# A change to a kernel

A Trainium2 kernel in Tile. Each change is traced through the code before it is run; then its result is given, and at the end why.

## The inputs

From the reference program:

~~~python
D_MODEL = 1024
BATCH = 1
SEQ = 1024
DEPTH = 2
N_MIXERS = 2
N_DIFF = (DEPTH + 1) // 2
N_GLA = DEPTH // 2
DIFF_HEADS = 8
DIFF_HEAD_DIM = 64
DIFF_V_DIM = 2 * DIFF_HEAD_DIM
DIFF_WIDTH = DIFF_HEADS * 2 * DIFF_HEAD_DIM
ROPE_THETA = 10000.0
Q_BLOCK = 128
LAMBDA_INIT_STD = 0.1
GLA_HEADS = 4
GLA_KEY_DIM = D_MODEL // 2
GLA_VAL_DIM = D_MODEL
GLA_DK = GLA_KEY_DIM // GLA_HEADS
GLA_DV = GLA_VAL_DIM // GLA_HEADS
GLA_GATE_RANK = 16
GLA_GATE_TEMP = 16.0
GLA_CHUNK = 64
D_FF = 2816
CONV_WIDTH = 3
NORM_EPS = 1e-6
kernel_name = 'hybrid_diffattn_gla_convffn'
_drawn_inputs = setup_inputs
def setup_inputs(seed: int = 0) -> dict:
    key = jax.random.key(seed)
    ks = jax.random.split(key, 20)
    f32 = jnp.float32
    def w(k, shape, fan_in):
        return jax.random.normal(k, shape, f32) * (fan_in ** -0.5)
    def gain(k, shape):
        return 1.0 + 0.01 * jax.random.normal(k, shape, f32)
    return {
        'x': jax.random.normal(ks[0], (BATCH, SEQ, D_MODEL), f32),
        'norm_mix': gain(ks[1], (DEPTH, D_MODEL)),
        'norm_ffn': gain(ks[2], (DEPTH, D_MODEL)),
        'norm_final': gain(ks[3], (D_MODEL,)),
        'diff_w_qkv': w(ks[4], (N_DIFF, D_MODEL, 3 * DIFF_WIDTH), D_MODEL),
        'diff_w_o': w(ks[5], (N_DIFF, DIFF_WIDTH, D_MODEL), DIFF_WIDTH),
        'diff_lambda': LAMBDA_INIT_STD * jax.random.normal(ks[6], (N_DIFF, 4, DIFF_HEAD_DIM), f32),
        'diff_subln': gain(ks[7], (N_DIFF, DIFF_V_DIM)),
        'gla_w_in': w(ks[8], (N_GLA, D_MODEL, 2 * GLA_KEY_DIM + 2 * GLA_VAL_DIM), D_MODEL),
        'gla_w_a1': w(ks[9], (N_GLA, D_MODEL, GLA_GATE_RANK), D_MODEL),
        'gla_w_a2': w(ks[10], (N_GLA, GLA_GATE_RANK, GLA_KEY_DIM), GLA_GATE_RANK),
        'gla_b_a': 0.1 * jax.random.normal(ks[11], (N_GLA, GLA_KEY_DIM), f32),
        'gla_norm': gain(ks[12], (N_GLA, GLA_DV)),
        'gla_w_o': w(ks[13], (N_GLA, GLA_VAL_DIM, D_MODEL), GLA_VAL_DIM),
        'ffn_w_up': w(ks[14], (DEPTH, D_MODEL, 2 * D_FF), D_MODEL),
        'ffn_conv_w': w(ks[15], (DEPTH, CONV_WIDTH, 2 * D_FF), CONV_WIDTH),
        'ffn_conv_b': 0.01 * jax.random.normal(ks[16], (DEPTH, 2 * D_FF), f32),
        'ffn_w_down': w(ks[17], (DEPTH, D_FF, D_MODEL), D_FF),
    }
def setup_inputs(seed=0):
    import zlib
    import numpy as np
    out = dict(_drawn_inputs(seed))
    spreads = {}
    factors = {'norm_mix': 3.114,
     'norm_ffn': 5.679,
     'norm_final': 35.906,
     'diff_subln': 5.497,
     'gla_norm': 64.0,
     'ffn_conv_b': 5.743,
     'gla_b_a': 2.875}
    for name, (base, spread) in spreads.items():
        noise = np.random.default_rng([zlib.crc32(name.encode()), seed]).standard_normal(out[name].shape)
        drawn = base * np.exp(spread * noise) if base else spread * noise
        out[name] = __import__('jax').numpy.asarray(drawn.astype(out[name].dtype))
    for name, factor in factors.items():
        out[name] = (out[name] * factor).astype(out[name].dtype)
    return out
~~~

## The kernel

This version passes the check below. Parts that the changes do not touch are left out, as marked.

~~~python
# ... lines 1 to 5 stand in the diff
from concourse import mybir
from concourse._compat import with_exitstack
F32 = mybir.dt.float32
F32R = mybir.dt.float32r
I32 = mybir.dt.int32
AF = mybir.ActivationFunctionType
ALU = mybir.AluOpType
PSUM = bass.MemoryType.PSUM
DRAM = bass.MemoryType.DRAM
P = 128
D = 1024
T = 1024
NT = T // P
KT = D // P
EPS = 1e-6
HEADS = 8
# ... lines 22 to 24 left out
GH = 4
# ... lines 26 to 30 left out
FF = 2816
NF = FF // P
# ... lines 33 to 36 left out
def trunk(ctx, tc, x, norm_mix, norm_ffn, norm_final, wqk, wv, w_o, lam_in, subln,
# ... lines 38 to 40 left out
    const = ctx.enter_context(tc.tile_pool(name="const", bufs=1))
    wpool = ctx.enter_context(tc.tile_pool(name="wpool", bufs=2))
    small = ctx.enter_context(tc.tile_pool(name="small", bufs=4))
    slots = ctx.enter_context(tc.tile_pool(name="slots", bufs=1))
    psb = ctx.enter_context(tc.tile_pool(name="psb", bufs=2, space=PSUM))
    psm = ctx.enter_context(tc.tile_pool(name="psm", bufs=4, space=PSUM))
    dram = ctx.enter_context(tc.tile_pool(name="dram", bufs=1, space=DRAM))
# ... lines 48 to 54 left out
    XH = const.tile([P, KT, T], F32R, name="XH")
    XL = const.tile([P, KT, T], F32R, name="XL")
    o_scr = dram.tile([2 * HEADS, P, T], F32, name="o_scr")
    h_scr = dram.tile([NT, P, D], F32, name="h_scr")
    r_scr = dram.tile([2, NT, P, D], F32, name="r_scr")
    g_scr = dram.tile([2, NF, P, T], F32, name="g_scr")
    def f32(ap):
        return ap.bitcast(F32)
    def slot(i, name, dt=F32, shape=None):
        return slots.tile(shape or [P, 1024], dt, name=name, tag=f"s{i}")
    class Ring:
        def __init__(self, ids, dt=F32):
            self.ids, self.n, self.dt = ids, 0, dt
        def __call__(self, name, shape=None, dt=None):
            i = self.ids[self.n % len(self.ids)]
            self.n += 1
            return slot(i, name, dt or self.dt, shape)
    def mm_ps(name):
        return psm.tile([P, 512], F32, name=name, tag="mm")
    def big_ps(name):
        return psb.tile([P, 1024], F32, name=name, tag="big")
    last_load = []
    def staged(src):
        st = wpool.tile([P, 1024], F32, name="st", tag="st", bufs=3)
        last_load.append(nc.sync.dma_start(st, src))
        return st
    order, loaded = [], []
    def prefetch(eng_lo=None):
        while len(loaded) < 2 and order and order[0] is not None:
            s = order.pop(0)
            loaded.append((s, split_w(s, eng_lo)))
    def load_w(src, eng_lo=None):
        prefetch(eng_lo)
        s, w = loaded.pop(0)
        assert str(s) == str(src), (s, src)
        return w
    def split_w(src, eng_lo=None):
        st = staged(src)
        hi, lo = (wpool.tile([P, 1024], F32R, name="w" + z, tag="w" + z, bufs=2) for z in "hl")
# ... lines 94 to 109 stand in the diff
            mm3(ps, wh[:, k, :], wl[:, k, :], XH[:, k, half(hf)], XL[:, k, half(hf)],
                k == 0, k == KT - 1)
    def project_tok(ps, w2, t):
        for k in range(KT):
            wh, wl = (z.rearrange("p (k c) -> p k c", k=4) for z in w2[k // 4])
            tok = slice(t * P, (t + 1) * P)
            mm3(ps, XH[:, k, tok], XL[:, k, tok], wh[:, k % 4, :], wl[:, k % 4, :],
                k == 0, k == KT - 1)
    def half(hf):
# ... lines 119 to 131 stand in the diff
        ss = small.tile([P, 2], F32, name="ss2")
        for dh in range(2):
            nc.scalar.activation(hn[:, half(dh)], src[:, half(dh)], AF.Square, scale=D ** -0.5,
                                 accum_out=ss[:, dh:dh + 1])
        ms = small.tile([P, 1], F32, name="ms")
        nc.vector.scalar_tensor_tensor(ms, ss[:, 0:1], EPS, ss[:, 1:2], op0=ALU.add, op1=ALU.add)
        rs = small.tile([P, 1], F32, name="rs")
        nc.gpsimd.tensor_tensor(rs, ms, mhalf, op=ALU.pow)
        for dh in range(2):
            nc.vector.scalar_tensor_tensor(hn[:, half(dh)], src[:, half(dh)], rs, gain[:, half(dh)],
                                           op0=ALU.mult, op1=ALU.mult)
        return hn
    def norm_to_X(hn, t):
        for g in range(2):
            pt = mm_ps("pt")
            for j in range(4):
                k = 4 * g + j
                nc.tensor.transpose(pt[:, j * P:(j + 1) * P], hn[:, k * P:(k + 1) * P], ident)
            pv = pt.rearrange("p (a b) -> p a b", a=4)
            dst = (slice(None), slice(4 * g, 4 * g + 4), slice(t * P, (t + 1) * P))
            nc.scalar.copy(XH[dst], pv)
            nc.vector.tensor_tensor(XL[dst], pv, f32(XH[dst]), op=ALU.subtract)
    class Blocks:
        def __init__(self, layer):
            self.tmp = TMP[layer]
            self.s = {n: [[slot(S_SLOTS[layer][n][2 * z + i], f"{n}{z}{i}", F32R, [P, 2, 512]) for i in range(2)]
                          for z in range(2)] for n in ("S2", "S3", "S4")}
        def parts(self, n):
            if n in self.s:
                return [[(2 * i, z) for i, z in enumerate(p)] for p in self.s[n]]
            d, tok = {"A11": (0, 0), "A12": (4, 0), "A22": (4, 1), "S1": (0, 1)}[n]
            return [[(0, X[:, d:d + 4, half(tok)])] for X in (XH, XL)]
        def operand(self, n, z, k):
            views = self.parts(n)[z]
            first, v = views[k // 2 if len(views) == 2 else 0]
            return v[:, k - first, :]
        def put(self, n, src, t):
            pt = mm_ps("pt")
            for k in range(4):
                nc.tensor.transpose(pt[:, k * P:(k + 1) * P], src[:, k * P:(k + 1) * P], ident)
            pv = pt.rearrange("p (a b) -> p a b", a=4)
            tok = slice(t * P, (t + 1) * P)
            for (k, hi), (_, lo) in zip(*self.parts(n)):
# ... lines 175 to 196 stand in the diff
            norm_to_X(*waiting.pop(0))
    def split_rows(src, i):
        hl = slot(i, "hl", F32R, [P, 2, 512])
        nc.vector.tensor_copy(hl[:, 0, :], src)
        nc.vector.tensor_tensor(hl[:, 1, :], src, f32(hl[:, 0, :]), op=ALU.subtract)
        return hl
    def rstd_rows(hl, y, tmp, n):
        ss = mm_ps("ssp")
        nc.tensor.matmul(ss, lhsT=ones, rhs=hl[:, 0, :], start=True, stop=False)
        nc.tensor.matmul(ss, lhsT=ones, rhs=hl[:, 1, :], start=False, stop=True)
        nc.vector.tensor_scalar(tmp, ss, 1.0 / n, EPS, op0=ALU.mult, op1=ALU.add)
        nc.scalar.activation(y, tmp, AF.Ln)
        nc.scalar.activation(y, y, AF.Exp, scale=-0.5)
# ... lines 210 to 232 stand in the diff
               {"S2": (14, 15, 16, 17), "S3": (6, 7, 2, 21), "S4": (12, 13, 27, 11)})
    UP_W = ((0, 20, 10, 12, 13, 26, 6), (0, 4, 26, 10, 24, 25, 22))
    UP_T = (7, 23)
    UP_C = ((8, 9, 7), (8, 9, 23))
    UP_U = ((4, 3, 5), (19, 3, 20))
    UP_R = ((1, 21), (1, 5))
    UP_R2 = ((2,), (18,))
    RES2 = ((14, 15, 16, 17, 18, 19, 22, 11), (14, 15, 16, 17, 6, 7, 2, 12))
    DOWN = (((0, 20, 10, 12), (13, 26, 6, 25), (24, 23, 27, 2), (1, 21, 8, 9)),
            ((0, 4, 26, 10), (24, 25, 22, 21), (13, 27, 11, 18), (1, 5, 8, 9)))
    class OutProjection:
        def __init__(self, layer, w_out, base, res_src):
            self.layer = layer
# ... lines 246 to 251 stand in the diff
                self.g[k] = slot(ih, "gh", F32R), slot(il, "gl", F32R)
# ... lines 253 to 301 stand in the diff
        def start(self):
            self.fetch(0)
            r1 = self.raw[0][0]
            self.block(0, "B11", r1[:, half(0)])
            self.block(0, "B21", r1[:, half(1)])
        def fetch(self, f):
            raw = self.raw[f] = [wpool.tile([P, 1024], F32, name="st", tag="st", bufs=3) for _ in range(3 if f else 2)]
            nc.sync.dma_start(raw[0], wup[self.layer, f])
            nc.sync.dma_start(raw[1], wup[self.layer, NF + f])
        def block(self, f, n, src):
            i, places = self.n % 11, UP_W[self.layer]
            self.n += 1
            tag = "w" + "hl"[(i - 7) % 2]
            w = (slot(places[i], f"uw{i}", F32R) if i < 7 else
                 wpool.tile([P, 1024], F32R, name=tag, tag=tag, bufs=2))
            nc.scalar.copy(w[:, half(0)], src)
            nc.gpsimd.tensor_tensor(w[:, half(1)], src, f32(w[:, half(0)]), op=ALU.subtract)
            self.w[f, n] = w
        def sums(self, f):
            if not f:
                self.raw[0].append(slot(UP_T[self.layer], "ut"))
            r1, r2, t = self.raw[f]
            one, two, sub = half(0), half(1), ALU.subtract
            nc.vector.tensor_tensor(t[:, one], r2[:, two], r1[:, one], op=sub)
            nc.vector.tensor_tensor(t[:, two], r2[:, one], t[:, one], op=sub)
            nc.vector.tensor_tensor(r2[:, two], r2[:, one], r2[:, two], op=sub)
            if f:
                self.block(f, "B11", r1[:, one])
                self.block(f, "B21", r1[:, two])
            self.block(f, "T2", t[:, two])
            nc.vector.tensor_tensor(t[:, two], r1[:, two], t[:, two], op=sub)
            self.block(f, "T3", r2[:, two])
        def others(self, f):
            _, r2, t = self.raw.pop(f)
# ... lines 336 to 355 stand in the diff
            product(x, f, "A11", "B11", True)
            nc.scalar.copy(rv[:, one], x)
            if f:
                third(f - 1)
            product(y, f, "A12", "B21", True)
            nc.vector.tensor_tensor(cg[:, one], y, rv[:, one], op=ALU.add)
            U[f] = x, rv, cg, cu
        def middle(f):
            x, rv, cg, cu = U[f]
            z = big_ps("ps_z")[:, one]
            U[f] += z,
            r2 = r2_ring("r2")[:, one]
            product(x, f, "S2", "T2", False)
            nc.scalar.copy(rv[:, two], x)
            product(z, f, "S3", "T3", True)
            product(x, f, "S1", "T1", False)
            nc.scalar.copy(r2, x)
            nc.vector.tensor_tensor(cu[:, two], z, r2, op=ALU.add)
        def third(f):
            x, _, _, cu, _ = U[f]
            product(x, f, "S4", "B22", False)
            nc.scalar.copy(cu[:, one], x)
        def end(f):
            _, rv, cg, cu, z = U.pop(f)
            product(z, f, "A22", "T4", False)
            nc.vector.tensor_tensor(cg[:, two], z, rv[:, two], op=ALU.add)
            b, a = u_ring("b"), u_ring("a")
            for u, c, n in ((b, cu, NF + f), (a, cg, f)):
                nc.scalar.activation(u, c, AF.Identity, bias=cv[:, n, 3:4], scale=cv[:, n, 2:3])
                nc.vector.scalar_tensor_tensor(u[:, 1:], c[:, :T - 1], cv[:, n, 1:2], u[:, 1:],
                                               op0=ALU.mult, op1=ALU.add)
                nc.vector.scalar_tensor_tensor(u[:, 2:], c[:, :T - 2], cv[:, n, 0:1], u[:, 2:],
                                               op0=ALU.mult, op1=ALU.add)
            nc.scalar.activation(a, a, AF.Silu)
            nc.vector.tensor_tensor(a, a, b, op=ALU.mult)
            nc.sync.dma_start(g_scr[layer, f], a)
        up.sums(0)
        up.others(0)
        up.fetch(1)
        for f in range(NF):
# ... lines 396 to 401 stand in the diff
            if f + 1 < NF:
                up.others(f + 1)
            if f + 2 < NF:
                up.fetch(f + 2)
        third(NF - 1)
        end(NF - 1)
        if order:
            order.pop(0)
        res, pairs = [], {}
# ... lines 411 to 427 stand in the diff
                    down(f)
            for t in range(NT):
                accumulate_tile(res, t, [pairs[f] for f in fs])
        for f in range(NF - 3, NF):
            if f not in pairs:
                down(f)
        gain = load_gain(gain_src)
        prefetch()
        hn_ring = Ring(HN[layer])
        for t in range(NT):
            accumulate_tile(res, t, [pairs[f] for f in range(NF - 3, NF)])
            flush(1)
            last = layer == 1 and t == NT - 1
            after(t, (norm_halves if last else norm_scale)(res[t], hn_ring("hn"), gain), res)
    temps = Ring([8, 10])
    def rope_stack_units(h, st, parts=False):
        roped, vt = [temps("qr"), temps("kr")], temps("vt")
        sh = slot(12, "sh")
        QL = slot(9 + 2 * (h % 2), "ql", F32R)
        QH = [slot(4 * (h % 2) + m, f"qh{m}", F32R) for m in range(2)]
        KS = [slot(4 * (h % 2) + 2 + m, f"ks{m}", F32R) for m in range(2)]
        vh, vl = (slot(18 + i, "v" + "hl"[i], F32R) for i in range(2))
        st[h] = QH, QL, KS, vh, vl
        W = {}
        lo, up = slice(0, 64), slice(64, 128)
        def rope(s, hf):
            ps = mm_ps("psq")
# ... lines 455 to 458 left out
            nc.vector.tensor_tensor(r, ps, st["cos"][:, cols], op=ALU.mult)
            nc.gpsimd.tensor_tensor(sh[:, cols], sh[:, cols], st["sin"][:, cols], op=ALU.mult)
            nc.gpsimd.tensor_tensor(r, r, sh[:, cols], op=ALU.add)
        def dma(dst, src):
            nc.sync.dma_start(f32(dst), f32(src))
        def stack_q():
            nc.scalar.copy(QH[0], roped[0])
            nc.gpsimd.tensor_tensor(QL, roped[0], f32(QH[0]), op=ALU.subtract)
            dma(QH[1][up], QH[0][up])
            dma(QH[1][lo], QH[0][up])
            dma(QH[0][up], QH[0][lo])
        def stack_k():
            kl = slot(12, "kl", F32R)
            nc.scalar.copy(KS[0], roped[1])
            nc.gpsimd.tensor_tensor(kl, roped[1], f32(KS[0]), op=ALU.subtract)
            dma(KS[1][up], KS[0][up])
            dma(KS[1][lo], kl[up])
            dma(KS[0][up], kl[lo])
        def value(hf):
            ps = mm_ps("psv")
            project_T(ps, W[2], hf)
            nc.scalar.copy(vt[:, half(hf)], ps)
        def value_T():
            for g in range(2):
                ps = mm_ps("psw")
# ... lines 484 to 486 left out
                nc.vector.tensor_tensor(vl[:, half(g)], ps, f32(vh[:, half(g)]), op=ALU.subtract)
        def load(s):
            W[s] = load_w((wqk[2 * h], wqk[2 * h + 1], wv[h])[s], nc.vector if h == 0 else None)
        if parts:
            return load, rope, stack_q, stack_k, value, value_T
        return [lambda: (load(0), rope(0, 0)), lambda: rope(0, 1),
# ... lines 493 to 496 left out
        for name, i, src in (("cos", 20, cos_t), ("sin", 21, sin_t), ("mask", 22, causal)):
# ... lines 498 to 514 left out
    def attention(st, proj, value_T):
# ... lines 516 to 519 left out
        def scores(h, i):
            w = (i + 1) * P
            QH, QL, KS, _, _ = st[h]
            qt = slice(i * P, (i + 1) * P)
            rc = small.tile([P, 2], F32, name="rc")
            sums = small.tile([P, 2], F32, name="sums")
            places = (p_place(h, i),) if w <= 512 else (p_place(h, i), 25)
# ... lines 527 to 541 left out
            for m in range(2):
# ... lines 543 to 547 left out
                nc.scalar.activation(pm[:, :w], pm[:, :w], AF.Exp, bias=nmax, scale=-1.0,
                                     accum_out=sums[:, m:m + 1])
# ... lines 550 to 557 left out
        def transposes(h, i, a):
# ... lines 559 to 561 left out
            for j0 in range(0, i + 1, 4):
# ... lines 563 to 567 left out
                ah, al = (z[:, :n, b * P:(b + 1) * P] for z in aT[h, g][j0 // 4])
# ... lines 569 to 571 left out
        def values(h, g):
            if g % 2 == 0:
                oT[h] = mm_ps("oT")
            o = oT[h][:, (g % 2) * 256:(g % 2) * 256 + 256]
            vh, vl = st[h][3:]
            nj = 2 * g + 2
            for j in range(nj):
                ah, al = aT[h, g][j // 4]
                q0 = P if j == nj - 1 else 0
                js = slice(j * P, (j + 1) * P)
                mm3(o[:, q0:], vh[:, js], vl[:, js], ah[:, j % 4, q0:], al[:, j % 4, q0:],
# ... lines 583 to 585 left out
        def finish(h, hf):
            o = oT[h]
            a = slot(13, "sq", F32, [P, 2, 512])
            nc.scalar.activation(a[:, 0, :], o, AF.Square)
            on = slot(27, "on")[:, :512]
            nc.scalar.mul(on, o, st["sub"])
            hl = split_rows(a[:, 0, :], 26)
            def rest():
                y = a[:, 1, :]
                rstd_rows(hl, y, a[:, 0, :], P)
                nc.vector.tensor_tensor(y, on, y, op=ALU.mult)
                if h == HEADS - 1:
                    proj.put(h, half(hf), y)
                else:
                    nc.sync.dma_start(o_scr[h, :, half(hf)], y)
            later.append(rest)
        pend, later = [], []
        def drain():
            while pend:
                h, i, a = pend.pop(0)
# ... lines 606 to 608 left out
        for h in range(HEADS):
            units = rope_stack_units(h + 1, st) if h + 1 < HEADS else proj.first_units()
            next_v = units.pop() if h + 1 < HEADS else None
            for i in range(NT):
                a = scores(h, i)
                for _ in range((UNITS, UNITS_FIRST, UNITS_LAST)[0 if 0 < h < HEADS - 1 else 1 if h == 0 else 2][i]):
                    if units:
                        units.pop(0)()
                while later:
                    later.pop(0)()
                drain()
                if i == 0 and value_T is not None:
                    value_T()
                pend.append((h, i, a))
            for u in units:
                u()
                while later:
# ... lines 626 to 633 stand in the diff
        st0 = wpool.tile([P, 1024], F32, name="st", tag="st", bufs=3).bitcast(I32)
        mv = st0[:, :len(LEVELS) * P].rearrange("p (a b) -> p a b", a=len(LEVELS))
        nc.sync.dma_start(mv, lvl_mask)
        nc.gpsimd.tensor_copy(masks, mv)
        gn = const.tile([P, 2], F32, name="gn")
        nc.sync.dma_start(gn, gnorm)
        ba = const.tile([P, GH], F32, name="ba")
        nc.sync.dma_start(ba, gba)
        a2s = wpool.tile([P, 1024], F32, name="st", tag="st", bufs=3)[:, :GH * DK]
        for i in range(P // 16):
            nc.sync.dma_start(a2s[16 * i:16 * i + 16], ga2)
        a2 = slot(25, "a2", F32R)[:, :GH * DK]
        nc.vector.tensor_copy(a2, a2s)
        nc.vector.tensor_tensor(a2[64:128], a2s[64:128], f32(a2[64:128]), op=ALU.subtract)
        z1 = slot(22, "z1", F32R)
        q, k, b, vs, sr, fac = {}, {}, {}, {}, {}, {}
        d_ring = Ring([8, 9, 10, 11])
        def gates():
            st = wpool.tile([P, 1024], F32, name="st", tag="st", bufs=3)
            a1f = st[:, :KT * 16].rearrange("p (k c) -> p k c", k=KT)
            nc.sync.dma_start(a1f, ga1)
            a1 = wpool.tile([P, 1024], F32R, name="wh", tag="wh", bufs=2).rearrange("p (k c) -> p k c", k=KT)
            av = a1.rearrange("p k (n z c) -> p k n z c", n=4, z=2)
            for n in range(4):
                nc.vector.tensor_copy(av[:, :, n, 0], a1f)
                nc.vector.tensor_tensor(av[:, :, n, 1], a1f, f32(av[:, :, n, 0]), op=ALU.subtract)
            for hf in range(2):
                ps = mm_ps("psz")
                for kk in range(KT):
                    nc.tensor.matmul(ps, lhsT=a1[:, kk, :], rhs=XH[:, kk, half(hf)], start=kk == 0, stop=False)
                    nc.tensor.matmul(ps, lhsT=a1[:, kk, :], rhs=XL[:, kk, half(hf)], start=False, stop=kk == KT - 1)
                z = z1[:, half(hf)]
                nc.scalar.copy(z, ps)
                for n in (32, 96):
                    nc.vector.tensor_tensor(z[n:n + 32], ps[n:n + 32], f32(z[n:n + 32]), op=ALU.subtract)
        def qk_units(hd):
            q[hd], k[hd] = slot(2 * (hd % 2), "q"), slot(2 * (hd % 2) + 1, "k")
            W = {}
            def unit(s, hf):
                if hf == 0:
                    W[s] = load_w(gqk[2 * hd + s])
                ps = mm_ps("psq")
                project_T(ps, W[s], hf)
                if s == 0:
                    nc.scalar.mul(q[hd][:, half(hf)], ps, DK ** -0.5)
                else:
                    nc.scalar.copy(k[hd][:, half(hf)], ps)
                flush()
            return [lambda s=s, hf=hf: unit(s, hf) for s in range(2) for hf in range(2)]
        def r_units(hd):
            sr[hd] = [slot(6 + e, "r") for e in range(2)]
            W = {}
            def unit(e, hf):
                if hf == 0:
                    W[e] = load_w(gr[2 * hd + e])
                ps = mm_ps("psr")
                project_T(ps, W[e], hf)
                last = nc.scalar.activation(sr[hd][e][:, half(hf)], ps, AF.Silu)
                if e == 1 and hf == 1:
                    with tc.issue_after(getattr(last, "ins", last)):
                        nc.scalar.preload_act_table_set("natural_log_exp_and_others")
            return [lambda e=e, hf=hf: unit(e, hf) for e in range(2) for hf in range(2)]
        def v_units(hd):
            vs[hd] = [[slot(14 + 2 * i + hf, "v" + "hl"[i], F32R, [P, 4, DV]) for hf in range(2)] for i in range(2)]
            W = []
            def unit(t):
                if t == 0:
                    W.extend(load_w(gv[2 * hd + i]) for i in range(2))
                ps = mm_ps("psv")
                project_tok(ps[:, :DV], W, t)
                vh, vl = (z[t // 4][:, t % 4, :] for z in vs[hd])
                nc.scalar.copy(vh, ps[:, :DV])
                nc.vector.tensor_tensor(vl, ps[:, :DV], f32(vh), op=ALU.subtract)
            return [lambda t=t: unit(t) for t in range(NT)]
        def decay(hd):
            b[hd] = slot(4 + hd % 2, "b")
            bb, e = b[hd], slot(12, "e")
# ... lines 711 to 723 left out
        def level_units(hd):
            acc = slot(24, "acc")
            av = acc.rearrange("p (c i) -> p c i", c=NCH)
            qq, kk, bb = q[hd], k[hd], b[hd]
# ... lines 728 to 738 left out
            def prepare(m):
                d = d_ring("d")
                def blocks(z):
                    return z.rearrange("p (n w) -> p n w", w=2 * m)
                bv, dv = blocks(bb), blocks(d)
                mid = bv[:, :, m - 1:m].broadcast_to([P, T // (2 * m), m])
                nc.vector.tensor_tensor(dv[:, :, :m], mid, bv[:, :, :m], op=ALU.subtract)
                nc.vector.tensor_tensor(dv[:, :, m:], bv[:, :, m:], mid, op=ALU.subtract)
                nc.scalar.activation(d, d, AF.Exp, scale=1.0 / 16)
                nc.gpsimd.tensor_tensor(dv[:, :, :m], dv[:, :, :m], blocks(kk)[:, :, :m], op=ALU.mult)
                nc.vector.tensor_tensor(dv[:, :, m:], dv[:, :, m:], blocks(qq)[:, :, m:], op=ALU.mult)
                return d
            def put(n, d):
                ps = big_ps("psl")
                pv, dv = (z.rearrange("p (c i) -> p c i", c=NCH) for z in (ps, d))
                ks, qs = slice(0, P - LEVELS[n]), slice(LEVELS[n], P)
                if n > 2:
                    ks = qs = slice(0, P)
                for c in range(NCH):
                    nc.tensor.matmul(pv[ks, c, qs], lhsT=dv[:, c, ks], rhs=dv[:, c, qs], start=True, stop=True)
                if n == 0:
                    nc.vector.tensor_copy(av[ks, :, qs], pv[ks, :, qs])
                else:
                    nc.vector.copy_predicated(av[ks, :, qs], masks[ks, n:n + 1, qs].broadcast_to([ks.stop, NCH, P - qs.start]),
                                              pv[ks, :, qs])
# ... lines 764 to 776 left out
        def inside(hd, av):
            EH, EL = (slot(18 + i, "e" + "hl"[i], F32R, [P, 4, 2, P]) for i in range(2))
# ... lines 779 to 784 left out
        def cross(hd, A):
            EH, EL, _ = A
# ... lines 787 to 820 left out
        def outputs(hd, hf, A, S):
            EH, EL, O = A
# ... lines 823 to 845 left out
        def normed(hd, hf, a, hl):
            y = a[:, 1, :]
            rstd_rows(hl, y, a[:, 0, :], DV)
            for e in range(2):
# ... lines 850 to 853 left out
                else:
                    nc.sync.dma_start(o_scr[HEADS + 2 * hd + e, :, half(hf)], r)
        def run(units, n=1):
            for _ in range(n):
                if units:
                    units.pop(0)()
# ... lines 860 to 866 left out
        for hd in range(GH):
            vu = nxt
            av, diagonal, prepare, put = level_units(hd)
            diagonal()
            ds = []
            for n, m in enumerate(LEVELS):
                ds.append(prepare(m))
                if n >= 1:
                    put(n - 1, ds[n - 1])
                run(vu)
            put(len(LEVELS) - 1, ds[-1])
            run(vu, NT)
            last = hd == GH - 1
            nxt = r_units(hd) + (proj.first_units() if last else qk_units(hd + 1))
            across(hd)
            A = inside(hd, av)
# ... lines 883 to 886 left out
            S = slot(21, "S", F32, [P, 3, DV])
# ... lines 888 to 891 left out
            if not last:
                decay(hd + 1)
            run(nxt, 2)
            rest = finish(hd, 0, outputs(hd, 0, A, S))
            run(nxt, 2)
            rest()
            rest = finish(hd, 1, outputs(hd, 1, A, S))
            run(nxt, 1)
            if not last:
                nxt = v_units(hd + 1)
                run(nxt, 2)
            else:
                run(nxt, 3)
            rest()
            if last:
                run(nxt, NT)
# ... lines 908 to 914 stand in the diff
                order += [gv[2 * hd], gv[2 * hd + 1]]
                order += [gr[2 * hd], gr[2 * hd + 1]]
                order += [gqk[2 * hd + 2], gqk[2 * hd + 3]] if hd + 1 < GH else []
    st = {}
    x_ring, h_ring = Ring([14, 15, 16, 17, 0, 1, 2, 3]), Ring([4, 5, 6, 7])
    xts = []
    for t in range(NT):
        xts.append(x_ring("xt"))
        nc.sync.dma_start(xts[t], x[t * P:(t + 1) * P, :])
        if t == 0:
            nc.sync.dma_start(ident, ident_in)
            gain = load_gain(norm_mix[0:1, :])
        if t == 3:
            prefetch(nc.vector)
    attention_consts(st)
    load, rope, stack_q, stack_k, value, value_T = rope_stack_units(0, st, True)
    for t in range(NT):
        norm_to_X(norm_scale(xts[t], h_ring("hn0"), gain), t)
        if t == 3:
            load(0)
            rope(0, 0)
        if t == 5:
            load(1)
            rope(1, 0)
    rope(0, 1)
    rope(1, 1)
    stack_q()
    load(2)
    value(0)
    stack_k()
    value(1)
# ... lines 946 to 964 stand in the diff
    quad, r = pos // 32, pos % 32
    freq = 16 * quad + r % 16
    inv = (1.0 / (ROPE_THETA ** (np.arange(0, 64, 2, dtype=np.float64) / 64))).astype(f4)
    ang = (np.arange(T, dtype=f4)[None, :] * inv[freq][:, None]).astype(np.float64)
    sign = np.where(r < 16, -1.0, 1.0)[:, None]
    cos = np.tile(np.cos(ang), (2, 1)).astype(f4)
    sin = np.tile(np.sin(ang) * sign, (2, 1)).astype(f4)
# ... lines 972 to 975 left out
    for n, m in enumerate(LEVELS):
        masks[:, n, :] = (j // (2 * m) == i // (2 * m)) & (j % (2 * m) < m) & (i % (2 * m) >= m)
    return cos, sin, causal, masks, np.eye(P, dtype=f4)
# ... lines 979 to 981 left out
def _units(w):
    s = _stationary(w)
    s[NF:] = np.concatenate([s[NF:, :, 512:], s[NF:, :, :512]], axis=2)
# ... lines 985 to 993 left out
def _layout(a):
    order = _rope_order()
    wq = a["diff_w_qkv"][0]
    qk = _stationary(wq[:, :2048]).reshape(2, HEADS, P, KT, P)[..., order]
# ... lines 998 to 1002 left out
    cw = cw.reshape(2, 4, 2 * NF, P).transpose(0, 3, 2, 1)
    cos, sin, causal, masks, eye = _constants()
    return {
        "x": a["x"][0], "norm_mix": a["norm_mix"], "norm_ffn": a["norm_ffn"],
        "norm_final": a["norm_final"][None, :],
# ... lines 1008 to 1020 left out
def kernel(**inputs):
# ... lines 1022 to 1025 left out
    for name, a in _layout({k: np.asarray(v) for k, v in inputs.items()}).items():
        a = np.ascontiguousarray(a)
        arrays[f"in_{name}_dram"] = a
        args.append(nc.dram_tensor(f"in_{name}_dram", a.shape, mybir.dt.from_np(a.dtype), kind="ExternalInput").ap())
    args.append(nc.dram_tensor("out_0_dram", (T, D), F32, kind="ExternalOutput").ap())
# ... lines 1031 to 1034 left out
~~~

## The check

Each version is built for the chip and then run in the instruction-level simulator with its race detector on. The run must end, and the outputs must be finite and agree with the reference within bounds. A version can fail by a data race, a semaphore race, a deadlock, NaN or inf, wrong values, a read of memory that it has not written, or a refusal by the build. The simulator fills memory that was never written with NaN and refuses most reads of bytes that still belong to an earlier tile. Tile gives a tile its slot at its first write; tiles of one tag take their slots in the order in which the code first writes them, while other ready work may be reordered; a deadlock over slots is found when the kernel is built.

## Change 1, to the kernel above

~~~diff
--- before.py
+++ after.py
@@ -1,5 +1,5 @@
 import math
-from contextlib import ExitStack, nullcontext
+from contextlib import ExitStack, contextmanager, nullcontext
 import numpy as np
 import concourse.bass as bass
 import concourse.tile as tile
@@ -94,16 +94,21 @@
         nc.scalar.copy(hi, st)
         (eng_lo or nc.gpsimd).tensor_tensor(lo, st, f32(hi), op=ALU.subtract)
         return hi, lo
-    def load_split(src, ih, il, name, eng_lo=None):
-        st = staged(src)
+    def split(st, ih, il, name, eng_lo=None):
         h, lo = slot(ih, name + "h", F32R), slot(il, name + "l", F32R)
         nc.scalar.copy(h, st)
         (eng_lo or nc.gpsimd).tensor_tensor(lo, st, f32(h), op=ALU.subtract)
         return h, lo
+    queue = []
+    @contextmanager
+    def in_order(new=False):
+        with tc.issue_after(queue[-1]) if queue and not new else nullcontext():
+            yield
+        queue[:] = [next(i for i in reversed(nc.cur_bb.bb.instructions) if i.engine == mybir.EngineType.PE)]
     def mm3(ps, ah, al, bh, bl, first, last, **kw):
         nc.tensor.matmul(ps, lhsT=ah, rhs=bh, start=first, stop=False, **kw)
         nc.tensor.matmul(ps, lhsT=ah, rhs=bl, start=False, stop=False, **kw)
-        return nc.tensor.matmul(ps, lhsT=al, rhs=bh, start=False, stop=last, **kw)
+        nc.tensor.matmul(ps, lhsT=al, rhs=bh, start=False, stop=last, **kw)
     def project_T(ps, w, hf):
         wh, wl = (z.rearrange("p (k c) -> p k c", k=KT) for z in w)
         for k in range(KT):
@@ -119,13 +124,16 @@
         return slice(512 * hf, 512 * hf + 512)
     def load_gain(src):
         return staged(src.broadcast_to([P, D]))
-    def norm_scale(src, hn, gain):
+    def norm_rs(src, squares):
         ss = small.tile([P, 1], F32, name="ss")
-        nc.scalar.activation(hn, src, AF.Square, accum_out=ss)
+        nc.scalar.activation(squares, src, AF.Square, accum_out=ss)
         ms = small.tile([P, 1], F32, name="ms")
         nc.vector.tensor_scalar(ms, ss, 1.0 / D, EPS, op0=ALU.mult, op1=ALU.add)
         rs = small.tile([P, 1], F32, name="rs")
         nc.gpsimd.tensor_tensor(rs, ms, mhalf, op=ALU.pow)
+        return rs
+    def norm_scale(src, hn, gain):
+        rs = norm_rs(src, hn)
         nc.vector.scalar_tensor_tensor(hn, src, rs, gain, op0=ALU.mult, op1=ALU.mult)
         return hn
     def norm_halves(src, hn, gain):
@@ -175,22 +183,21 @@
                 ks = pv[:, k:k + hi.shape[1], :]
                 nc.scalar.copy(hi[:, :, tok], ks)
                 nc.vector.tensor_tensor(lo[:, :, tok], ks, f32(hi[:, :, tok]), op=ALU.subtract)
-        def add(self, h0, h1, t):
+        def first_row(self, h0, t):
+            for i, n in enumerate(("A11", "A12")):
+                self.put(n, h0[:, half(i)], t)
+        def sums(self, h0, h1, t):
             a11, a12, a21, a22 = h0[:, half(0)], h0[:, half(1)], h1[:, half(0)], h1[:, half(1)]
-            tmp = slot(self.tmp, "tmp")
-            s3, s2 = tmp[:, half(0)], tmp[:, half(1)]
+            s3 = slot(self.tmp, "tmp")[:, half(t % 2)]
             eng = nc.vector if t == 3 else nc.gpsimd
-            self.put("A11", a11, t)
             nc.gpsimd.tensor_tensor(s3, a11, a21, op=ALU.subtract)
-            self.put("A12", a12, t)
             eng.tensor_tensor(a21, a21, a22, op=ALU.add)
-            eng.tensor_tensor(s2, a21, a11, op=ALU.subtract)
-            self.put("A22", a22, t)
-            nc.gpsimd.tensor_tensor(a11, a12, s2, op=ALU.subtract)
-            self.put("S2", s2, t)
-            self.put("S3", s3, t)
-            self.put("S1", a21, t)
-            self.put("S4", a11, t)
+            eng.tensor_tensor(a11, a21, a11, op=ALU.subtract)
+            nc.gpsimd.tensor_tensor(a12, a12, a11, op=ALU.subtract)
+            return (("A22", a22), ("S2", a11), ("S3", s3), ("S1", a21), ("S4", a12))
+        def others(self, blocks, t):
+            for n, src in blocks:
+                self.put(n, src, t)
     waiting = []
     def flush(lag=0):
         while len(waiting) > lag:
@@ -210,23 +217,28 @@
         nc.vector.scalar_tensor_tensor(tmp, tmp, -0.5, y, op0=ALU.mult, op1=ALU.mult)
         nc.vector.tensor_tensor(tmp, tmp, y, op=ALU.mult)
         nc.vector.scalar_tensor_tensor(y, tmp, 1.5, y, op0=ALU.add, op1=ALU.mult)
-    def accumulate_tile(res, t, pairs, res_src=None):
-        old = res[t]
-        if old is None:
-            old = res[t] = slot(RES[1][t], f"res{t}")
-            nc.sync.dma_start(old, res_src(t))
+    def accumulate_tiles(res, ts, pairs):
+        ps = [mm_ps("pacc") for _ in range(2 * len(ts))]
+        for n, ((gh, gl), (wh, wl)) in enumerate(pairs):
+            for i, p in enumerate(ps):
+                tok, dh = slice(ts[i // 2] * P, (ts[i // 2] + 1) * P), i % 2
+                mm3(p, gh[:, tok], gl[:, tok], wh[:, half(dh)], wl[:, half(dh)],
+                    n == 0, n == len(pairs) - 1)
+        for i, p in enumerate(ps):
+            r, dh = res[ts[i // 2]], i % 2
+            nc.vector.tensor_tensor(r[:, half(dh)], p, r[:, half(dh)], op=ALU.add)
+    def accumulate_tile(res, t, pairs):
         for dh in range(2):
             ps = mm_ps("pacc")
             for n, ((gh, gl), (wh, wl)) in enumerate(pairs):
                 tok = slice(t * P, (t + 1) * P)
                 mm3(ps, gh[:, tok], gl[:, tok], wh[:, half(dh)], wl[:, half(dh)],
                     n == 0, n == len(pairs) - 1)
-            nc.vector.tensor_tensor(res[t][:, half(dh)], ps, old[:, half(dh)], op=ALU.add)
+            nc.vector.tensor_tensor(res[t][:, half(dh)], ps, res[t][:, half(dh)], op=ALU.add)
     RES = ((0, 1, 2, 3, 20, 21, 4, 5), (0, 1, 18, 3, 4, 5, 19, 20))
-    G_SLOTS = ({0: (8, 9), 1: (10, 12), 2: (22, 25), 3: (11, 24), 4: (23, 27), 5: (10, 12), 6: (13, 26), 7: (6, 7)},
-               {0: (8, 9), 1: (26, 10), 2: (2, 21), 3: (12, 13), 4: (27, 11), 5: (26, 10), 6: (24, 25), 7: (22, 23)})
-    W_SLOTS = ({2: (14, 15), 3: (16, 17), 4: (18, 19), 5: (8, 9)},
-               {2: (14, 15), 3: (16, 17), 4: (6, 7), 5: (8, 9)})
+    G_SLOTS = ({0: (8, 9), 1: (10, 12), 2: (11, 22), 3: (23, 24), 4: (25, 14), 5: (10, 12), 6: (13, 26), 7: (6, 7)},
+               {0: (8, 9), 1: (26, 10), 2: (2, 21), 3: (27, 12), 4: (11, 13), 5: (26, 10), 6: (24, 25), 7: (22, 23)})
+    W_SLOTS = ({4: (15, 16), 5: (8, 9)}, {2: (14, 15), 3: (16, 17), 5: (8, 9)})
     HN = ((2, 4, 3), (18, 19, 3))
     TMP = (5, 20)
     S_SLOTS = ({"S2": (14, 15, 16, 17), "S3": (18, 19, 22, 25), "S4": (11, 24, 23, 27)},
@@ -246,6 +258,7 @@
             self.slots, self.w_slots = G_SLOTS[layer], W_SLOTS[layer]
             self.w_out, self.base, self.res_src = w_out, base, res_src
             self.res, self.g, self.pairs = [None] * NT, {}, {}
+            self.raw, self.late = {}, []
         def put(self, k, cols, y):
             if k not in self.g:
                 ih, il = self.slots[k]
@@ -253,49 +266,91 @@
             gh, gl = self.g[k]
             nc.scalar.copy(gh[:, cols], y)
             nc.vector.tensor_tensor(gl[:, cols], y, f32(gh[:, cols]), op=ALU.subtract)
+        def stage(self, k):
+            if k not in self.g and k not in self.raw:
+                self.raw[k] = [staged(o_scr[self.base + k])] + ([staged(self.w_out[k])] if k in self.w_slots else [])
         def prepare(self, ks):
             for k in ks:
-                g = self.g.get(k) or load_split(o_scr[self.base + k], *self.slots[k], "g", nc.vector)
-                w = load_split(self.w_out[k], *self.w_slots[k], "w", nc.vector if k % 2 else None) if k in self.w_slots else load_w(self.w_out[k])
+                self.stage(k)
+                g = self.g.get(k)
+                if g is None:
+                    g = split(self.raw[k].pop(0), *self.slots[k], "g", None if k == 2 else nc.vector)
+                if k in self.w_slots:
+                    w = split(self.raw[k].pop(0) if k in self.raw else staged(self.w_out[k]), *self.w_slots[k], "w")
+                else:
+                    w = load_w(self.w_out[k])
                 self.pairs[k] = g, w
         def first_units(self):
+            early = range(6) if self.base == 0 else (0, 1, 4, 5, 3)
+            late = (6, 7) if self.base == 0 else (2, 6, 7)
+            def load(t):
+                self.res[t] = slot(RES[self.layer][t], f"res{t}")
+                nc.sync.dma_start(self.res[t], self.res_src(t))
             def begin():
                 with tc.issue_after(last_load[-1].ins):
-                    for t in range(NT) if self.base == 0 else (0, 1, 3, 4, 5):
-                        self.res[t] = slot(RES[self.layer][t], f"res{t}")
-                        nc.sync.dma_start(self.res[t], self.res_src(t))
+                    for t in early:
+                        load(t)
                 self.prepare((0, 1))
-            return ([begin]
-                    + [lambda t=t: accumulate_tile(self.res, t, [self.pairs[0], self.pairs[1]], self.res_src)
-                       for t in (range(NT) if self.base == 0 else (0, 1, 4, 5, 3, 2, 6, 7))])
+            def unit(t):
+                if t in late:
+                    load(t)
+                accumulate_tile(self.res, t, [self.pairs[0], self.pairs[1]])
+                if t == early[-1]:
+                    self.stage(2)
+                if t == late[0]:
+                    self.prepare((2,))
+            return [begin] + [lambda t=t: unit(t) for t in (*early, *late)]
         def rest(self, gain_src, up):
             layer, res = self.layer, self.res
-            self.prepare((2, 3, 4))
-            for t in (2, 6, 3, 7, 0, 4, 1, 5):
-                accumulate_tile(res, t, [self.pairs[k] for k in (2, 3, 4)])
+            self.prepare((3, 4))
+            pairs = [self.pairs[k] for k in (2, 3, 4)]
+            for n, t in enumerate((2, 6, 3, 7, 0, 4, 1, 5)):
+                if n != 1:
+                    with in_order(n == 0):
+                        (accumulate_tiles(res, (2, 6), pairs) if n == 0 else accumulate_tile(res, t, pairs))
+                if n == 1:
+                    while self.late:
+                        with in_order():
+                            self.late.pop(0)()
                 if t % 4 > 1:
                     nc.sync.dma_start(r_scr[layer, t], res[t])
             self.prepare((5, 6, 7))
             gain = load_gain(gain_src)
             X, hn = Blocks(layer), Ring(HN[layer])
-            done = []
+            pairs = [self.pairs[k] for k in (5, 6, 7)]
             def tile(t):
-                accumulate_tile(res, t, [self.pairs[k] for k in (5, 6, 7)])
+                with in_order():
+                    accumulate_tile(res, t, pairs)
                 nc.sync.dma_start(r_scr[layer, t], res[t])
-                h = norm_scale(res[t], hn("hn"), gain)
+                return norm_rs(res[t], big_ps("squares"))
+            def scale(t, rs):
+                h = hn("hn")
+                nc.vector.scalar_tensor_tensor(h, res[t], rs, gain, op0=ALU.mult, op1=ALU.mult)
                 if t % 4 < 2:
                     res[t + 2] = slot(RES[layer][t], f"res{t + 2}")
                     nc.sync.dma_start(res[t + 2], r_scr[layer, t + 2])
                 return h
+            done = None
             for t in range(4):
                 if t == 3:
                     up.start()
-                h0 = tile(t)
-                while done:
-                    X.add(*done.pop(0))
-                done.append((h0, tile(t + 4), t))
-            X.add(*done.pop(0))
-            return X
+                h0 = scale(t, tile(t))
+                if done:
+                    with in_order():
+                        X.first_row(done[0], t - 1)
+                    blocks = X.sums(*done, t - 1)
+                rs = tile(t + 4)
+                if done:
+                    with in_order():
+                        X.others(blocks, t - 1)
+                done = h0, scale(t + 4, rs)
+            with in_order():
+                X.first_row(done[0], 3)
+            blocks = X.sums(*done, 3)
+            def last():
+                with in_order():
+                    X.others(blocks, 3)
+            return X, last
     class UpWeights:
         def __init__(self, layer):
             self.layer, self.raw, self.n, self.w = layer, {}, 0, {}
@@ -336,20 +391,19 @@
             self.block(f, "T1", t[:, half(0)])
             self.block(f, "B22", r2[:, half(0)])
             self.block(f, "T4", t[:, half(1)])
-    def ffn(layer, X, up, gain_src, after):
+    def ffn(layer, X, last_blocks, up, gain_src, after):
         cv = const.tile([P, 2 * NF, 4], F32, name="cv", tag="cv")
         nc.sync.dma_start(cv, conv[layer])
         c_ring, u_ring, r_ring, r2_ring = (Ring(z[layer]) for z in (UP_C, UP_U, UP_R, UP_R2))
         one, two = half(0), half(1)
         def product(ps, f, a, b, first):
             w = up.w.pop((f, b))
-            with tc.issue_after(behind.pop()) if behind else nullcontext():
+            with in_order():
                 for k in range(4):
                     hi, lo = (slice(z * 512 + k * P, z * 512 + (k + 1) * P) for z in range(2))
-                    last = mm3(ps, w[:, hi], w[:, lo], X.operand(a, 0, k), X.operand(a, 1, k),
-                               first and k == 0, k == 3, skip_group_check=not first)
-            behind.append(last.ins)
-        U, behind = {}, []
+                    mm3(ps, w[:, hi], w[:, lo], X.operand(a, 0, k), X.operand(a, 1, k),
+                        first and k == 0, k == 3, skip_group_check=not first)
+        U = {}
         def begin(f):
             x, y, rv = mm_ps("ps_x"), mm_ps("ps_y"), r_ring("rv")
             cg, cu = c_ring("cg"), c_ring("cu")
@@ -396,6 +450,8 @@
             begin(f)
             if f:
                 end(f - 1)
+            else:
+                last_blocks()
             if f + 1 < NF:
                 up.sums(f + 1)
             middle(f)
@@ -411,17 +467,22 @@
         for t in range(NT):
             res.append(slot(RES2[layer][t], f"res{t}"))
             nc.sync.dma_start(res[t], r_scr[layer, t])
+        def places(f):
+            n = f % 6
+            if n < 4:
+                return [slot(i, z, F32R) for i, z in zip(DOWN[layer][n], ("gh", "gl", "wdh", "wdl"))]
+            return [z[:, 2 * (n - 4) + i, :] for i in range(2) for z in (XH, XL)]
         def down(f):
-            gh, gl, wh, wl = (slot(i, n, F32R) for i, n in zip(DOWN[layer][f % 4], ("gh", "gl", "wdh", "wdl")))
+            gh, gl, wh, wl = places(f)
             for hi, lo, src in ((wh, wl, wdn[layer, f]), (gh, gl, g_scr[layer, f])):
                 st = staged(src)
                 nc.scalar.copy(hi, st)
                 nc.gpsimd.tensor_tensor(lo, st, f32(hi), op=ALU.subtract)
             pairs[f] = (gh, gl), (wh, wl)
-        groups = [(0,)] + [(f, f + 1) for f in range(1, NF - 3, 2)]
+        groups = [(0, 1), (2, 3, 4)] + [(f, f + 1) for f in range(5, NF - 3, 2)]
         assert groups[-1][-1] == NF - 4
-        down(0)
-        down(1)
+        for f in range(3):
+            down(f)
         for fs in groups:
             for f in fs:
                 if f not in pairs:
@@ -626,8 +687,7 @@
                     later.pop(0)()
             if h + 1 == HEADS:
                 drain()
-                while later:
-                    later.pop(0)()
+                proj.late = later
             value_T = next_v
     def gla(proj):
         masks = slot(23, "masks", I32, [P, len(LEVELS), P])
@@ -908,7 +968,7 @@
     for h in range(HEADS):
         order += [wqk[2 * h], wqk[2 * h + 1], wv[h]]
     for layer, w_out in enumerate((w_o, g_o)):
-        order += [w_out[k] for k in (0, 1, 6, 7)] + [None]
+        order += [w_out[k] for k in ((0, 1, 2, 3, 6, 7), (0, 1, 4, 6, 7))[layer]] + [None]
         if layer == 0:
             order += [gqk[0], gqk[1]]
             for hd in range(GH):
@@ -946,19 +1006,19 @@
     proj = OutProjection(0, w_o, 0, lambda t: x[t * P:(t + 1) * P, :])
     attention(st, proj, value_T)
     up = UpWeights(0)
-    blocks = proj.rest(norm_ffn[0:1, :], up)
+    X, last_blocks = proj.rest(norm_ffn[0:1, :], up)
     def keep(t, hn, res):
         nc.sync.dma_start(h_scr[t], res[t])
         waiting.append((hn, t))
-    ffn(0, blocks, up, norm_mix[1:2, :], keep)
+    ffn(0, X, last_blocks, up, norm_mix[1:2, :], keep)
     proj2 = OutProjection(1, g_o, HEADS, lambda t: h_scr[t])
     gla(proj2)
     up = UpWeights(1)
-    blocks = proj2.rest(norm_ffn[1:2, :], up)
+    X, last_blocks = proj2.rest(norm_ffn[1:2, :], up)
     def store(t, hn, res):
         for cols in (half(0), half(1)) if t == NT - 1 else (slice(0, D),):
             nc.sync.dma_start(out[t * P:(t + 1) * P, cols], hn[:, cols])
-    ffn(1, blocks, up, norm_final, store)
+    ffn(1, X, last_blocks, up, norm_final, store)
 def _constants():
     f4 = np.float32
     pos = np.arange(64)
~~~

### Trace

1. The diff, hunk by hunk.
 - Import: `contextmanager`.
 - `load_split` becomes `split`, which takes a staged tile. New `queue`/`in_order` puts NoSync edges between PE blocks. `mm3` returns nothing.
 - `norm_scale` is cut into `norm_rs` plus the scale.
 - `Blocks.add` becomes `first_row`, `sums`, `others`; each tile `tmp` is half used.
 - `accumulate_tiles`: four `mm` tiles at once. `accumulate_tile` loses `res_src`. G_SLOTS and W_SLOTS change.
 - `stage`, `prepare`, `first_units`, `rest` are reordered; k=2 is prepared earlier, and `late` is deferred.
 - `ffn` takes `last_blocks`; `down` uses six places, two of them in XH/XL; the groups change.
 - `proj.late = later`; the `order` list changes; the callers change.

2. Weight order against `load_w`'s assert. Layer 0 `order` is (0,1,2,3,6,7), and W_SLOTS has {4,5}. Prepares run (0,1), (2,), (3,4), (5,6,7), so loads are 0,1,2,3,6,7. Layer 1 is (0,1,4,6,7) with W_SLOTS {2,3,5}: loads 0,1,4,6,7. Both match, and the `None` still stops the prefetch.

3. Tags `wh`/`wl` (2 buffers) and `st` (3), layer 0. `load_w(1)` prefetches w2, whose copy waits for w0; that ends with the units of pairs 0 and 1. `stage(2)` takes one `st`. `prepare((2,))` prefetches w3 (waits for w1, same units). In `rest`, `load_w(3)` prefetches w6, whose `st` stays held until w2 is released after the first loop. `stage(4)` then needs two `st` tiles (o4, w4). Is that 1 + 2 = 3 of 3? Yes, because o3 and w3 are released by work that does not depend on the loop. Later o5, w5, o6, w7 and gain come after that. No cycle.

4. Layer 1: `load_w(1)` prefetches w4 (one `st` held until the units end), and `stage(2)` takes o10 and w2: three. Their slots (2,21) and (14,15) hold GLA tiles whose last readers do not need the staged tiles. o3 and w3 follow. `load_w(4)` prefetches w6, waiting for w1, which the units free. It closes.

5. `raw` bookkeeping. For k in w_slots, `raw[k]` is [o, w]; the first pop is g, the second w. For k=7 (layer 0) and 6,7 (layer 1) `g` comes from `put`, and neither is in w_slots. `prepare((5,6,7))` comes after the `late` loop, so g[7] has both halves.

6. First loop of `rest`. `in_order(n == 0)` drops the old queue. `accumulate_tiles(res, (2, 6), pairs)` takes 4 `mm` tiles, all of `psm`. Each is its own 2 KiB bank, so the interleaved groups do not clear each other's written bits (the Trainium skill, PSUM page: `first_mm` clears one bank). Then n=1 runs `late`, which needs an `ssp` bank, freed by the vector adds. r_scr stores for t=2 and t=6 both follow the adds. Tiles 3,7,0,4,1,5 complete the eight.

7. The deferred `rest()` is now forced on PE behind the (2,6) tiles. It holds s13 (`sq`), s26 (`hl`) and s27 (`on`). Does any operand of that first block wait for them? g2 (11,22), g3 (23,24), g4 (25,14), w4 (15,16): none. g6 (13,26) is prepared afterwards. The old g4 on 27 would have made a cycle; the new table removes it. `oT`'s bank is read by Square and mul issued in `finish`, so the fourth `mm` bank comes free.

8. g2 on s11 and s22 is written in a unit of head 7, while QL of head 7 (9+2=11) and the mask live there. UNITS_LAST is left out. Even if emitted before the last scores, the copy just waits; nothing in the scores reads g2, and the pair is first used in `rest`. The late loads of res 6 and 7 use s4 and s5 as before, only issued later than in the old `begin`.

9. `late` for `gla` stays `[]`; that loop is skipped. A block without a PE instruction would only re-find the last one; none occurs.

10. `sums` algebra. S3 = a11-a21; a21 += a22 is S1; a11 = S1-a11 is S2; a12 = a12-S2 is S4. These equal the old values. `first_row` transposes A11 and A12 before the in-place writes, so the write waits. Operands are SBUF, legal for gpsimd. Only the written half of `tmp` is read.

11. `norm_rs(res[t], big_ps("squares"))`: ScalarE writes fp32 to PSUM, which the Trainium skill's PSUM page allows; 1024 elements, unread afterwards. `psb` takes 2×2 banks and `psm` 4: eight as before.

12. HN ring with PE order, layer 0 slots 2,4,3: h0=2, h4=4, h1=3, h5=2, h2=4, h6=3, h3=2, h7=4. At t=1, h5 on s2 needs `others(0)`, which is emitted after `tile(5)` and before `scale(5)`. `tile(5)` itself needs only res[5] and pairs. h2 on s4 also needs `others(0)`, already emitted. h6 on s3 needs `others(1)`, emitted before it. No cycle. Reloads: res[2] on s0 after `scale(0)`, res[6] on s20, res[3] on s1, res[7] on s21, each before its tile.
 - TMP s5 was res[7], free after its r_scr store. S slots 14, 15, 16, 22, 25, 11, 24, 23, 27 are all free after the first loop and `late`.
 - Layer 1: HN 18,19,3 and TMP 20 are stored residual slots; S slots 2,21,14-17,27,12,13,11 are g2, w2, w3, g3, g4. The same argument closes it.

13. `last_blocks` runs after `begin(0)`. Held meanwhile: s2, s4, s5 (layer 0), or s18, s19, s20. What does `begin(0)` and the first seven weight blocks need? UP_W 0,20,10,12,13,26,6; UP_T 7; cg/cu 8,9; rv 1. Layer 1: 0,4,26,10,24,25,22; 23; 8,9; 1. No overlap. UP_R2 (2 or 18) and UP_U come only in `middle` and `end`, after it. Banks: x and y leave two `mm` for the `pt` tiles. A11 and A12 of all four pairs precede the first two products; S2 and the rest precede `middle`. `st`: gain plus two raws is 3, and `fetch(1)` waits for gain's last scale, which precedes it.

14. `in_order` on exit looks up `nc.cur_bb.bb.instructions`; whether traced instructions stand there under that name is builder behaviour that no printed line shows. Every edge runs from a later PE instruction to an earlier one. The products keep the chain that `behind` gave.

15. `down` places. n=4 is XH0, XL0, XH1, XL1; n=5 is planes 2 and 3. Each view is [P,1024] F32R, as a slot is. Groups: (0,1), (2,3,4), (5,6) … (17,18); 18 = NF-4, so the assert holds. Reuse: f=10 over f=4 comes after group (2,3,4); f=11 over f=5 likewise. The writes come after all products on X.
 - Does the tail's `flush(1)`, writing XH for the next layer, destroy a live pair? f=19,20,21 give n=1,2,3: slots. f=16,17 are read in earlier groups. It closes.

16. Weighing. No certain fault stands. The riskiest new order is `late` behind the (2,6) block, closed by `4: (25, 14)` leaving 13, 26, 27 alone; next are the XH places, closed by f%6 of 19 to 21. What remains is slot deadlock in left-out lines and the builder lookup. A pass is forecast.

Verdict before the run: it passes the check (chance of passing: 77 in 100).

### Result

The version deadlocked.

~~~text
DeadlockException: Deadlock detected!
Tile masks_10615 (needed by I-10618, InstTensorCopy from kernel.py::697) is waiting for a slot of tag 's23' of pool 'slots' (bufs=1); all of that tag's slots are held by gl_10246.
Tile st_10718 (needed by I-10719, InstDMACopy from kernel.py::79) is waiting for a slot of tag 'st' (without tag= or offset=, a tile's tag is its name) of pool 'wpool' (bufs=3); all of that tag's slots are held by st_10269, st_10616, st_10623.
Tile a2_10632 (needed by I-10633, InstTensorCopy from kernel.py::706) is waiting for a slot of tag 's25' of pool 'slots' (bufs=1); all of that tag's slots are held by wdl_10236.
Tile hn_10305 (needed by I-10307, InstActivation from kernel.py::129) is waiting for a slot of tag 's2' of pool 'slots' (bufs=1); all of that tag's slots are held by wdl_10248.
If the tiles on a line above must be live at the same time, raise bufs= for their tag or give some of them another tag.
  line 1091, in kernel: with tile.TileContext(nc, schedule_with_timeline_sim=True) as tc:
~~~

## Trying a fix

The message's last tile line says `hn_10305`, first written by the Square activation, waits for `s2`, held by `wdl_10248`. That fits layer 0's tail: `HN[0]` starts with 2. With `n = f % 6`, the last three pairs f=19, 20, 21 take `DOWN` rows 1, 2, 3, and row 2 ends in slot 2. Under `f % 4` they took rows 3, 0, 1. Pair 20 is read until tile 7. At t=2 `flush(1)` transposes tile 0's `hn` into a `pt` of tag `mm`, which must be first written before tile 3's `pacc`; so tile 7 waits for `hn`, which waits for tile 7. The waits on `s23`, `s25` and `st` likely follow. Row 2 must fall to f=18, so rows 0 and 2 swap. Layer 1 has the same overlap on `s18`.

~~~diff
--- before.py
+++ after.py
@@ -251,6 +251,6 @@
     UP_R2 = ((2,), (18,))
     RES2 = ((14, 15, 16, 17, 18, 19, 22, 11), (14, 15, 16, 17, 6, 7, 2, 12))
-    DOWN = (((0, 20, 10, 12), (13, 26, 6, 25), (24, 23, 27, 2), (1, 21, 8, 9)),
-            ((0, 4, 26, 10), (24, 25, 22, 21), (13, 27, 11, 18), (1, 5, 8, 9)))
+    DOWN = (((24, 23, 27, 2), (13, 26, 6, 25), (0, 20, 10, 12), (1, 21, 8, 9)),
+            ((13, 27, 11, 18), (24, 25, 22, 21), (0, 4, 26, 10), (1, 5, 8, 9)))
     class OutProjection:
         def __init__(self, layer, w_out, base, res_src):
~~~

Pairs 19, 20 and 21 now hold exactly the slots that the passing kernel's last three held, none of them in `HN`. Slots 2 and 18 end with pair 18, before the tail. The new cost is that `down(0)` waits for the last S4 product and `r2`, all earlier and independent of `st`. No slot is added. The remaining risk is a second fault later, in the second mixer or layer 1, which this build never passed. Chance of passing: 84 in 100.

The patched version passed the check.

The run confirms that slot deadlock is gone and that the check finds no second fault behind it; the patched version was not run on a chip. For the check the swap cures the fault and keeps the whole change. In exchange, pair 0 now waits for the last S4 product. The row could also be chosen in `places`. No run tested layer 1's line alone.

## Why change 1 failed

The rule that decides is Tile's, stated with the check: tiles of one tag are first written in code order, so a `pt` that cannot be written yet holds back every later `pacc` of tag `mm`. Before the change, the last three blocks took rows of `DOWN[0]` that avoid 2, 3 and 4, so no `hn` waited for a pair still being read.

On a chip. The build stops while the instructions are being ordered, so no program exists and nothing reaches a chip.

The trace in hindsight. Step 15 went wrong. It computed "f=19,20,21 give n=1,2,3: slots" and closed, having tested only whether `flush(1)` overwrites XH planes. It assumed that landing in ordinary slots was harmless, without reading rows 1 to 3 of `DOWN[0]` against the `HN[0]` ring of the same loop.

Step 12 traced `HN` only in `rest`, not at its second use, `hn_ring`. Its slot list is also incomplete: it drops 17, 18 and 19 for layer 0, and 6 and 7 for layer 1. Step 16 placed the remaining deadlock risk in left-out lines, though the tail is printed.

In layer 1, where the failing version shared s18, `store` adds nothing to `waiting`, so the `pt` link is missing there. Whether that overlap alone would stop the build was not run; the patched version removes it as well.

To carry over. When a change alters the modulus that picks slots in a rotation, recompute which rows the last live group lands on, and intersect them with every ring first written while that group is still being read. Where an overlap exists, look for a tag whose write order puts the waiting tile's reader ahead of the holder's last reader.
